# A change to a kernel

A Trainium2 kernel in raw Bass. Each change is traced through the code before it is run; then its result is given, and at the end why.

## The inputs

From the reference program:

~~~python
D_MODEL = 2048
BATCH = 1
SEQ = 256
DEPTH = 1
D_MIX = D_MODEL
D_SSD = D_MIX // 2
SSD_HEAD_DIM = 64
SSD_HEADS = D_SSD // SSD_HEAD_DIM
SSD_GROUPS = 2
SSD_HEADS_PER_GROUP = SSD_HEADS // SSD_GROUPS
SSD_STATE = 128
SSD_CONV = 5
SSD_CHUNK = 128
SSD_CONV_DIM = D_SSD + 2 * SSD_GROUPS * SSD_STATE
D_POOL = D_MIX - D_SSD
POOL_WINDOWS = (2, 4, 8, 16)
POOL_GROUPS = len(POOL_WINDOWS)
POOL_GROUP_DIM = D_POOL // POOL_GROUPS
D_IN_PROJ = D_SSD + SSD_CONV_DIM + 2 * SSD_HEADS + D_POOL
D_FF = 5632
FFN_CONV = 3
D_PLE = 256
EPS = 1e-6
F32 = jnp.float32
DEPTH_2 = 2
N_MIXERS = 2
N_FOX_LAYERS = (DEPTH_2 + 1) // 2
N_RET_LAYERS = DEPTH_2 // 2
FOX_HEAD_DIM = 128
FOX_HEADS = D_MODEL // FOX_HEAD_DIM
FOX_WIDTH = FOX_HEADS * FOX_HEAD_DIM
FOX_BLOCK = 128
FOX_IN_COLS = 4 * FOX_WIDTH + FOX_HEADS
RET_QK_DIM = 256
RET_HEADS = D_MODEL // RET_QK_DIM
RET_V_DIM = 2 * RET_QK_DIM
RET_QK_WIDTH = RET_HEADS * RET_QK_DIM
RET_V_WIDTH = RET_HEADS * RET_V_DIM
RET_CHUNK = 128
def setup_inputs(seed=0):
    out = dict(first_inputs(seed))
    for name, value in second_inputs(seed + 1).items():
        if name != "x":
            out[name + "_2"] = value
    return out
def setup_inputs(seed=0):
    import zlib
    import numpy as np
    out = dict(_drawn_inputs(seed))
    spreads = {}
    factors = {'mix_norm_pre': 2.675,
     'mix_norm_post': 3.727,
     'ssd_conv_b': 3.243,
     'ssd_norm': 5.015,
     'ffn_norm_pre': 3.505,
     'ffn_norm_post': 4.981,
     'ffn_conv_b': 5.13,
     'ple_norm_pre': 8.0,
     'ple_norm_post': 5.334,
     'fox_q_gain_2': 8.0,
     'fox_k_gain_2': 8.0,
     'ssd_d': 4.978}
    for name, (base, spread) in spreads.items():
        noise = np.random.default_rng([zlib.crc32(name.encode()), seed]).standard_normal(out[name].shape)
        drawn = base * np.exp(spread * noise) if base else spread * noise
        out[name] = __import__('jax').numpy.asarray(drawn.astype(out[name].dtype))
    for name, factor in factors.items():
        out[name] = (out[name] * factor).astype(out[name].dtype)
    return out
~~~

## The kernel

This version passes the check below. Parts that the changes do not touch are left out, as marked.

~~~python
import itertools
from collections import namedtuple
from contextlib import ExitStack
import numpy as np
import concourse.bass as bass
from concourse import mybir
F32 = mybir.dt.float32
FR = mybir.dt.float32r
ALU = mybir.AluOpType
ACT = mybir.ActivationFunctionType
AX = mybir.AxisListType.X
T = 256
D = 2048
KT = D // 128
# ... lines 15 to 17 left out
NHL = 5
AHEAD = 4
ALPHA = 4.0 ** 0.25
EARLY = 10
# ... lines 22 to 65 left out
def layout():
    uses, placed, count = [], [], {"tile": 0, "step": 0}
    def begin(kind, arg, operand, form="turned", cols=256):
# ... lines 69 to 75 left out
    def late(u, *step):
        place(u, 0, step)
    def use(b, mat, col, k0, n, first=True, last=True):
# ... lines 79 to 82 left out
    def block(kind, arg, operand, mat, col, ks, form="turned", cols=256):
        b = begin(kind, arg, operand, form, cols)
        for k0, n in ks:
            u = use(b, mat, col, k0, n, (k0, n) == ks[0], (k0, n) == ks[-1])
        return u
# ... lines 88 to 94 left out
        for i, (v, phase, v0, seq, step) in enumerate(placed):
# ... lines 96 to 106 left out
        for step in at_switch:
# ... lines 108 to 114 left out
    full = [(k, 4) for k in range(0, 16, 4)]
    nat = [(k, 2) for k in range(0, 16, 2)]
# ... lines 117 to 125 left out
    for c, col in ((8, 2048), (10, 2304), (0, 1024), (2, 1280), (4, 1536), (6, 1792)):
# ... lines 127 to 212 left out
    for c in range(0, 16, 2):
        if c == 0:
            first_two = side_by_side(*[("pgate", i, ("xa", 2), "w_ple_gate", 128 * i) for i in (0, 2)])
        e = first_two[c // 2] if c < 4 else block("pgate", c, ("xa", 2), "w_ple_gate", 128 * c, full,
# ... lines 217 to 222 left out
    flush(e)
    ends["pgate"] = e
    place(e, 4, ("res_rows", 2))
    for j in range(0, 16, 2):
        place(e + j // 4, 4, ("res", 2, j))
    place(e, 4, ("gains",))
    xa3 = ("xa", 3)
    for g in range(4):
# ... lines 231 to 258 stand in the diff
        for i in range(0, 11, 2):
            late(n + 22 + i // 2, "shift_tiles", layer, i)
        late(n + 28, "shift_last", layer)
        late(n + 25, "early_mean", layer, EARLY)
        late(n + 30, "early_mean", layer, EARLY + 2)
    n = len(uses)
    ends["fox_out"] = two_first("fox_out", ("fox",), "fox_w_out", full, 1, [], True)
    norm_steps(0, n)
    place(ends["fox_out"], 4, ("layer_norm", 0))
    xa4 = ("xa", 4)
    for half in range(2):
        for h in range(4 * half, 4 * half + 4):
            place(len(uses) - 1, 5, ("load_decay", h))
            block("rv", h, xa4, "ret_w_in", 2 * D + 512 * h, nat, "natural", 512)
            e = block("rq", h, xa4, "ret_w_in", 256 * h, full)
            late(e + 1, "rq_turn", h)
            e = block("rk", h, xa4, "ret_w_in", D + 256 * h, full)
            late(e + 1, "rk_turn", h)
            for n, step in enumerate(("ret_scores", "ret_values", "ret_sum", "ret_mean", "ret_centre", "ret_square")):
# ... lines 278 to 288 left out
    for u, _, _, _, step in sorted(placed, key=lambda p: p[:4]):
        at[u].append(step)
    return uses, at, ends
class Signal:
# ... lines 293 to 296 left out
    def both(self, *names):
        self.n += 1
        for name in names:
            assert name not in self.at, name
            self.at[name] = self.n
        return self.sem, 1
    def of(self, *name):
        return self.sem, self.known[name] if self.known else 1
    def now(self):
        return self.sem, self.n
# ... lines 307 to 311 left out
    def wait_ge(self, sem, n):
        if n > self.passed.get(sem.name, 0):
            self.engine.wait_ge(sem, n)
            self.passed[sem.name] = n
# ... lines 316 to 320 left out
def pieces_in_order(x):
# ... lines 322 to 327 left out
    flat = []
# ... lines 329 to 332 left out
def block_kernel(nc, a, out):
# ... lines 334 to 337 left out
    with ExitStack() as ctx:
# ... lines 339 to 346 left out
        S1 = sb("S1", [128, 16, T])
        S2 = sb("S2", [128, 16, T])
        par = sb("par", [128, NPAR])
        con = sb("con", [128, NCON])
        X = sb("X", [128, 1632])
# ... lines 352 to 355 left out
        sq = sb("sq", [128, 2, T])
        ev = sb("ev", [128, 6, T])
        sm = sb("sm", [128, 522])
        hot = sb("hot", [48, 16], FR)
        rows = sb("rows", [48, 2 * T], FR)
        bank = [ctx.enter_context(nc.psum_tensor(f"bank{i}", [128, 512], F32)) for i in range(8)]
# ... lines 362 to 368 left out
        names = ("piece_tile", "side", "w_high", "w_low", "x_high", "x_low", "squares", "act_evac", "act_val",
                 "vec_evac", "vec_val", "pool_val")
# ... lines 371 to 375 left out
        def cc(name):
            return con[:, CCOL[name]:CCOL[name] + (128 if name in ("ident", "ones") else 256)]
        def flat(ap):
            return ap.rearrange("p k t -> p (k t)")
        def f32(ap):
            return ap.bitcast(F32)
        ident, ones, up, lo = cc("ident"), cc("ones"), cc("tri_up"), cc("tri_lo")
        eps6, eps5, eps128 = sm[:, 516:517], sm[:, 517:518], sm[:, 518:519]
# ... lines 384 to 394 left out
        rowf = flat(S2[0:16, 8:10, :])
# ... lines 396 to 399 left out
        def conv_y(c, j):
            return ev[:, 2 * (CONV.index(c) % 2) + j, :]
        def pool_y(g, j):
            return ev[:, 2 * (g % 2) + j, :]
        def z_y(c, j):
            return ev[:, 2 * (c // 2 % 2) + j, :]
        s2 = flat(S2[:, :, :])
        gpad = [s2[:, 256 + 264 * i:256 + 264 * i + 258] for i in range(4)]
        gbuf = [s2[:, 1536 + 256 * i:1536 + 256 * i + 256] for i in range(4)]
        vbuf = [s2[:, 2560 + 256 * i:2560 + 256 * i + 256] for i in range(4)]
        pbuf = X[:, 0:512].rearrange("p (k t) -> p k t", k=2)
        def pgate_y(c, j):
            return ev[:, 2 * (c // 2 % 3) + j, :]
        q_t = [S1[:, i, :] for i in range(4)]
        k_t = [S1[:, 4 + i, :] for i in range(4)]
        g_t = [S1[:, 8 + i, :] for i in range(4)]
        v_t = flat(S1[:, 12:16, :]).rearrange("p (s c) -> p s c", s=2)
# ... lines 417 to 423 stand in the diff
        rk = [S2[:, 6 + i, :] for i in range(2)]
        rg = [S2[:, 8 + i, :] for i in range(4)]
        rv = flat(S2[:, 0:4, :]).rearrange("p (s c) -> p s c", s=2)
        ro = [S2[:, 12 + i, :] for i in range(4)]
        dec = [X[:, 384 * i:384 * i + 384] for i in range(2)]
        pt = [X[:, 768 + 384 * i:768 + 384 * i + 384] for i in range(2)]
        HELD = (ends["fox_out"] - 1, ends["fox_out"])
        BY_POOL = 4
# ... lines 432 to 434 left out
        def logs(w):
            return [sm[:, 192 + w * i:192 + w * i + w] for i in range(5)]
# ... lines 437 to 441 left out
        tile_of = {(s.block.kind, s.block.arg): s.block.tile for s in uses}
        by_act = {b.tile + j for b in {s.block for s in uses} if b.kind in ("ple", "fv", "rv") for j in range(b.tiles)}
        def emptied(n):
            return (act_evac if n in by_act else vec_evac).of("tile", n)
        def pieces(i):
            s = uses[i]
            r, hi, lo_ = [t[i % m][:, 0:s.n * s.cols] for t, m in ((raw, NRAW), (whi, NHL), (wlo, NHL))]
            if s.block.form == "stacked":
                both = whi[i % NHL][:, 0:2 * s.n * s.cols].rearrange("p (k c) -> p k c", k=s.n)
# ... lines 451 to 454 left out
        PRE = ("ffn_pre", "ple_pre", None)
# ... lines 456 to 501 left out
        def tensor_program(pe, q):
            def mm(o, w, x, start, stop=False):
                return pe.matmul(o, w, x, start=start, stop=stop, skip_group_check=True)
            def piece(u):
# ... lines 506 to 508 left out
                if b.form == "stacked":
                    n, both = b.tile, whi[u % NHL][:, 0:2 * s.n * s.cols].rearrange("p (k c) -> p k c", k=s.n)
# ... lines 511 to 520 left out
                for k in range(s.n):
                    x = operand(b.operand, s.k0 + k)
                    q.wait_ge(*x_low.of(*b.operand, s.k0 + k))
                    for j in range(b.tiles):
                        n = b.tile + j
                        B = bank[n % 4]
# ... lines 527 to 554 left out
            for u in range(-1, N):
                if u >= 0:
                    piece(u)
                for step, *k in at[u]:
# ... lines 559 to 606 left out
                    elif step == "decay":
                        h, = k
                        B = bank[4 + h % 2]
# ... lines 610 to 633 left out
                    elif step == "res_rows":
# ... lines 635 to 643 left out
                        m.then_inc(*side("res_sums", r))
                        q.wait_ge(*vec_val.of("res_rows", r))
                        q.wait_ge(*(vec_val.of("res", r - 1, 15) if r else act_evac.of("args", 15)))
                        for t in range(2):
                            m = mm(bank[5][:, 128 * t:128 * t + 128], rsn[:, t:t + 1].broadcast_to((128, 128)), ident,
                                   t == 0, t == 1)
                        m.then_inc(*side("res_factor", r))
                    elif step == "forget_turn":
                        q.wait_ge(*vec_evac.of("tile", tile_of["forget", 0]))
                        q.wait_ge(*act_evac.of("z_norm", 1))
                        for t in range(2):
                            m = pe.transpose(bank[7][:, 32 * t:32 * t + 32], ev[0:32, 4, 128 * t:128 * t + 128],
                                             ident[0:32, 0:32])
                        m.then_inc(*side("forget_turn"))
                    elif step == "forget_sums":
                        q.wait_ge(*vec_val.of("forget"))
                        q.wait_ge(*act_evac.of("h_factor", 1))
                        mm(bank[6][:, 0:16], up[:, 0:128], fz[:, 0:16], True)
                        mm(bank[6][:, 16:32], ones, fz[:, 0:16], False)
# ... lines 663 to 711 stand in the diff
                    elif step == "attend":
# ... lines 713 to 722 stand in the diff
                        l, = k
                        q.wait_ge(*pool_val.of("tile_sum", l, EARLY - 1))
                        q.wait_ge(*(act_evac.of("ret_norm", 7) if l else vec_val.of("soft_in", 14)))
                        mm(bank[4][:, 0:T], ones, acc[:, :], True, True).then_inc(*side("shift", l))
                    elif step == "early_mean":
                        l, first = k
                        if first == EARLY:
                            q.wait_ge(*(act_evac.of("ret_values", 7, 1) if l else vec_val.of("soft_in", 15)))
                        for j in (first, first + 1):
                            q.wait_ge(*vec_val.of("shifted", l, j))
                            mm(bank[5][:, 0:T], ones, S2[:, j, :], j == EARLY)
                    elif step == "layer_norm":
                        l, = k
                        q.wait_ge(*pool_val.of("square_sum", l, KT - 3))
                        q.wait_ge(*(act_evac.of("ret_values", 7, 1) if l else vec_val.of("attended", 15)))
                        mm(bank[6][:, 0:T], ones, acc[:, :], True)
                        for j in (KT - 2, KT - 1):
                            q.wait_ge(*vec_evac.of("last", l, j))
                            m = mm(bank[5][:, 0:T], ones, S2[:, j, :], False, j == KT - 1)
# ... lines 742 to 746 left out
                    elif step == "ret_scores":
                        h, = k
                        B = bank[4]
# ... lines 750 to 756 left out
                    elif step == "ret_values":
# ... lines 758 to 760 left out
                        for i in range(2):
                            B = bank[5 + i]
# ... lines 763 to 781 left out
        def scalar_program(act, q):
# ... lines 783 to 796 left out
            def operand_high(r, j):
                q.wait_ge(*(vec_val if j < 2 else pool_val).of("h", r, j))
                q.wait_ge(*piece_tile.of("used", XA_FREE[r]))
                scale = pc(PRE[r], j) if PRE[r] else 1.0
                act.activation(xa[:, j, 0:T], hT[:, j, :], ACT.Copy, scale=scale).then_inc(*x_high("xa", r + 1, j))
            for u in range(-1, N):
                if 0 <= u < N - AHEAD and u not in HELD:
                    split(u + AHEAD)
                for step, *k in at[u]:
                    if step == "start":
                        q.wait_ge(par_in, 16)
                        for j in range(KT):
                            q.wait_ge(x_in[j // 4], 16)
                            act.activation(xa[:, j, 0:T], hT[:, j, :], ACT.Copy,
                                           scale=pc("mix_pre", j)).then_inc(*x_high("xa", 0, j))
# ... lines 812 to 823 left out
                    elif step == "h_factor":
                        r, = k
                        q.wait_ge(*vec_val.of("eps"))
                        if r < 0:
                            q.wait_ge(*side.of("h_column", r))
                            act.activation(rsn[:, :], bank[4][:, 0:2], ACT.Sqrt, scale=1.0 / D,
                                           bias=eps6).then_inc(*act_evac("h_column", r))
# ... lines 831 to 833 left out
                        act.activation(rs[:, :], bank[5 if r < 0 else 6][:, 0:T], ACT.Sqrt, scale=1.0 / D,
                                       bias=eps6).then_inc(*act_evac("h_factor", r))
                    elif step == "conv_taps" and k[1] == 0:
                        c, _, _ = k
                        for j in range(2):
# ... lines 839 to 842 left out
                            act.activation(conv_y(c, j), conv_pad(c, j)[:, 0:T], ACT.Identity, scale=pc("conv_w", 5 * (c + j)),
                                           bias=pc("conv_b", c + j)).then_inc(*act_val("tap", c, j))
# ... lines 845 to 888 left out
                    elif step == "pool_out_split":
                        g, = k
                        for j in range(2):
                            q.wait_ge(*vec_evac.of("tile", tile_of["pool_out", g] + j))
                            act.activation(xb[:, 8 + 2 * g + j, 0:T], ev[:, 4 + j, :], ACT.Copy,
                                           scale=pc("pool_scale", 2 * g + j)).then_inc(*x_high("xb", 8 + 2 * g + j))
# ... lines 895 to 906 left out
                    elif step == "z_norm":
# ... lines 908 to 911 left out
                        act.activation(rs2[:, :], bank[7][:, 0:T], ACT.Sqrt, scale=1.0 / 512,
                                       bias=eps6).then_inc(*act_evac("z_norm", g))
# ... lines 914 to 928 left out
                    elif step == "res_rows":
                        r, = k
                        q.wait_ge(*side.of("res_sums", r))
                        act.activation(rsn[:, :], bank[4][:, 0:2], ACT.Sqrt, scale=1.0 / D,
                                       bias=eps6).then_inc(*act_evac("res_rows", r))
# ... lines 934 to 974 left out
                    elif step == "pgate_square":
                        for i in (k[0], k[0] + 1):
                            q.wait_ge(*(pool_val.of("sum", 2, i - 2) if i >= 2 else side.of("res_sums", 1)))
                            q.wait_ge(*vec_val.of("product", i))
                            act.activation(sq[:, i % 2, :], S1[:, i, :], ACT.Square).then_inc(*squares("sum", 2, i))
                    elif step == "fv":
                        g = k[0].arg
                        for j in range(2):
                            n = k[0].tile + j
                            q.wait_ge(*(side.of("attend", 4 * g - 1) if g else pool_val.of("h", 2, KT - 1)))
                            q.wait_ge(*piece_tile.of("tile", n))
                            act.activation(v_t[:, j, :], bank[n % 4][:, :], ACT.Copy).then_inc(*act_evac("tile", n))
                    elif step == "fgate_silu":
                        g, i = k
                        for j in range(2):
                            q.wait_ge(*vec_evac.of("tile", tile_of["fgate", (g, i)] + j))
                            q.wait_ge(*(x_low.of("fox", 4 * g - 4 + i + j) if g else pool_val.of("h", 2, KT - 1)))
                            act.activation(g_t[i + j], ev[:, i + j, :], ACT.Silu).then_inc(*act_val("fgate", g, i + j))
                    elif step == "forget_turn":
# ... lines 994 to 1039 stand in the diff
                        q.wait_ge(*vec_val.of("soft_max", h, 0))
                        act.activation(p[:, 0:128], p[:, 0:128], ACT.Exp, bias=s[:, 0:1],
                                       accum_out=s[:, 2:3]).then_inc(*act_val("soft_exp", h, 0))
                        q.wait_ge(*vec_val.of("soft_max", h, 1))
                        act.activation(p[:, 128:384], p[:, 128:384], ACT.Exp, bias=s[:, 1:2],
                                       accum_out=s[:, 3:4]).then_inc(*act_val("soft_exp", h, 1))
# ... lines 1046 to 1051 stand in the diff
                        q.wait_ge(*vec_val.of("attended", h))
                        act.activation(xb[:, h, 0:T], g_t[h % 4], ACT.Copy).then_inc(*x_high("fox", h))
                    elif step == "shift":
                        l, = k
                        q.wait_ge(*side.of("shift", l))
                        q.wait_ge(*(vec_val.of("centre", 7, 3) if l else vec_evac.of("tile", tile_of["pgate", 14] + 1)))
                        act.activation(rs[:, :], bank[4][:, 0:T], ACT.Copy,
                                       scale=1.0 / (128 * EARLY)).then_inc(*act_evac("shift", l))
                    elif step == "shift_tiles":
                        l, first = k
                        for j in range(max(first - 2, 0), first):
                            q.wait_ge(*vec_val.of("shifted", l, j))
                            if l == 0:
                                q.wait_ge(*side.of("attend", 15))
                                q.wait_ge(*x_low.of("fox", 15))
                            act.activation(S1[:, j, :], S2[:, j, :], ACT.Square).then_inc(*squares("norm", l, j))
                    elif step in ("fox_out", "ret_out1"):
                        l = int(step == "ret_out1")
                        for j in range(2):
                            i = k[0].arg + j
                            if EARLY <= i < KT - 2:
                                q.wait_ge(*vec_val.of("shifted", l, i))
                                act.activation(S1[:, i, :], S2[:, i, :], ACT.Square).then_inc(*squares("norm", l, i))
# ... lines 1075 to 1081 stand in the diff
                        l, = k
                        q.wait_ge(*side.of("mean", l))
                        q.wait_ge(*vec_evac.of("last", l, KT - 1))
                        act.activation(rs[:, :], bank[5][:, 0:T], ACT.Copy, scale=1.0 / D).then_inc(*act_evac("mean", l))
                        q.wait_ge(*vec_val.of("variance", l))
                        act.activation(rs2[:, :], rs2[:, :], ACT.Sqrt, bias=eps5).then_inc(*act_val("root", l))
                        if l == 0:
                            split(HELD[0] + AHEAD)
                        for j in range(KT + 1):
                            if j < KT:
                                q.wait_ge(*vec_val.of("normed", l, j))
                                act.activation(hT[:, j, :], S2[:, j, :], ACT.Identity, scale=pc("ln_g", 16 * l + j),
                                               bias=pc("ln_b", 16 * l + j)).then_inc(*act_val("h_normed", l, j))
                            if j and l == 0:
                                q.wait_ge(*piece_tile.of("used", ends["fox"]))
                                q.wait_ge(*act_val.of("h_normed", 0, j - 1))
                                act.activation(xa[:, j - 1, 0:T], hT[:, j - 1, :], ACT.Copy).then_inc(*x_high("xa", 4, j - 1))
# ... lines 1099 to 1132 left out
                    elif step == "ret_mean":
# ... lines 1134 to 1136 left out
                        act.activation(rs[:, :], bank[7][:, 0:T], ACT.Copy,
                                       scale=1.0 / 512).then_inc(*act_evac("ret_mean", h))
# ... lines 1139 to 1147 left out
                    elif step == "ret_norm":
# ... lines 1149 to 1151 left out
                        act.activation(rs2[:, :], bank[4][:, 0:T], ACT.Sqrt, scale=1.0 / 512,
                                       bias=eps6).then_inc(*act_evac("ret_norm", h))
# ... lines 1154 to 1158 left out
        def vector_program(dve, q):
            def tt(o, x, y, op):
                return dve.tensor_tensor(o, x, y, op)
            def stt(o, x, s, y, op0, op1):
                return dve.scalar_tensor_tensor(out=o, in0=x, scalar=s, in1=y, op0=op0, op1=op1)
# ... lines 1164 to 1168 left out
            def add_halves(o, b):
                return dve.tensor_reduce(o, halves(b), AX, ALU.add)
# ... lines 1171 to 1203 left out
            for u in range(-1, N):
                if 0 <= u < N - AHEAD and u not in HELD:
                    split(u + AHEAD)
                for step, *k in at[u]:
# ... lines 1208 to 1460 left out
                    elif step == "pgate_product":
                        c, = k
                        q.wait_ge(*pool_val.of("h_sum", 1, KT - 1))
                        for j in range(2):
                            q.wait_ge(*act_evac.of("tile", tile_of["ple", c] + j))
                            q.wait_ge(*act_val.of("pgate", c + j))
                            tt(S1[:, c + j, :], pgate_y(c, j), S2[:, c + j, :],
                               ALU.mult).then_inc(*vec_val("product", c + j))
                    elif step == "gains":
                        tt(gains, pc("q_gain"), pc("k_gain"), ALU.mult).then_inc(*vec_val("gains"))
                    elif step == "forget":
                        n = k[0].tile
                        q.wait_ge(*vec_val.of("product", KT - 1))
                        q.wait_ge(*piece_tile.of("tile", n))
                        add_halves(ev[0:32, 4, :], bank[n % 4][0:32, :]).then_inc(*vec_evac("tile", n))
                    elif step == "forget_turn":
                        q.wait_ge(*side.of("forget_turn"))
                        add_stacked(fz, bank[7], 16).then_inc(*vec_val("forget", "sum"))
                        q.wait_ge(*vec_val.now())
                        for t in range(2):
                            m = tt(fz[:, 16 * t:16 * t + 16], fz[:, 16 * t:16 * t + 16], pc("b_f", 0, 16), ALU.add)
                        m.then_inc(*vec_val("forget", "z"))
                        r = logs_of("forget", 32)
                        stt(fz, fz, 0.0, r, ALU.min, ALU.subtract).then_inc(*vec_val("forget"))
                    elif step == "forget_sums":
                        q.wait_ge(*side.of("forget_sums"))
                        dve.tensor_copy(cn, bank[6][:, 0:32]).then_inc(*vec_val("forget_sums"))
# ... lines 1488 to 1494 stand in the diff
                        for j in range(2):
                            n = k[0].tile + j
                            q.wait_ge(*(act_val.of("fgate", g - 1, i + j) if g else vec_val.of("product", KT - 1)))
# ... lines 1498 to 1541 stand in the diff
                        q.wait_ge(*vec_val.of("soft_masked", h, 1))
                        dve.tensor_reduce(s[:, 1:2], p[:, 128:384], AX, ALU.max,
                                          negate=True).then_inc(*vec_val("soft_max", h, 1))
                    elif step == "soft_scale":
                        h, = k
                        p, s = P[h % 2], stat[h % 2]
                        q.wait_ge(*act_val.of("soft_exp", h, 1))
                        dve.reciprocal(s[:, 4:6], s[:, 2:4]).then_inc(*vec_val("soft_inverse", h))
                        q.wait_ge(*vec_val.now())
                        ts(p[:, 0:128], p[:, 0:128], s[:, 4:5], None, ALU.mult)
                        ts(p[:, 128:384], p[:, 128:384], s[:, 5:6], None, ALU.mult).then_inc(*vec_val("soft", h))
                    elif step == "attend":
                        h, = k
                        q.wait_ge(*act_val.of("fgate", h // 4, h % 4))
                        q.wait_ge(*side.of("attend", h))
                        tt(g_t[h % 4], bank[6][:, 0:T], g_t[h % 4], ALU.mult).then_inc(*vec_val("attended", h))
                    elif step == "attend_split":
# ... lines 1559 to 1702 left out
            def tt(o, x, y, op):
                return pool.tensor_tensor(o, x, y, op)
# ... lines 1705 to 1892 left out
def kernel(**inputs):
# ... lines 1894 to 1898 left out
    def col(v, n=1):
# ... lines 1900 to 1931 left out
~~~

## The check

Each version is built for the chip and then run in the instruction-level simulator with its race detector on. The run must end, and the outputs must be finite and agree with the reference within bounds. A version can fail by a data race, a semaphore race, a deadlock, NaN or inf, wrong values, a read of memory that it has not written, or a refusal by the build. The simulator fills memory that was never written with NaN and refuses most reads of bytes that still belong to an earlier tile.

## Change 1, to the kernel above

~~~diff
--- before.py
+++ after.py
@@ -231,28 +231,31 @@
         def gates(i):
             e = block("fgate", (g, i), xa3, "fox_w_in", 3 * D + 512 * g + 128 * i, full)
             late(e + 1, "fgate_silu", g, i)
-        if g:
-            gates(0)
-        block("fv", g, xa3, "fox_w_in", 2 * D + 512 * g, nat, "natural", 512)
+        def values():
+            block("fv", g, xa3, "fox_w_in", 2 * D + 512 * g, nat, "natural", 512)
+        def queries_keys():
+            for w, col in (("fq", 0), ("fk", D)):
+                e = block(w, g, xa3, "fox_w_in", col + 512 * g, nat, "natural", 512)
+                late(e + 1, w + "_norm", g)
+                late(e + 3, w + "_turn", g)
+            for i, n in enumerate((4, 5, 7, 8)):
+                for step in ("scores", "soft", "soft_exp", "soft_scale", "turn_p", "attend", "attend_split"):
+                    late(e + n, step, 4 * g + i)
+                    n += 1
+        if g < 3:
+            values()
         if g == 0:
             e = block("forget", 0, xa3, "fox_w_in", 4 * D, [(0, 16)], "stacked", cols=16)
             late(e + 1, "forget_turn")
             late(e + 3, "forget_sums")
+        if g < 3:
             gates(0)
-        if g < 3:
-            gates(2)
-        for i in (0, 2):
-            e = block("fq", (g, i), xa3, "fox_w_in", 512 * g + 128 * i, full)
-            late(e + 1, "fq_total", g, i)
-            late(e + 2, "fq_norm", g, i)
-            e = block("fk", (g, i), xa3, "fox_w_in", D + 512 * g + 128 * i, full)
-            late(e + 1, "fk_total", g, i)
-            late(e + 2, "fk_norm", g, i)
-            for j in range(2):
-                for n, step in enumerate(("scores", "soft", "soft_exp", "soft_scale", "turn_p", "attend", "attend_split")):
-                    late(e + 3 + j + n, step, 4 * g + i + j)
-        if g == 3:
-            gates(2)
+            queries_keys()
+        else:
+            queries_keys()
+            values()
+            gates(0)
+        gates(2)
     ends["fox"] = len(uses) - 1
     def norm_steps(layer, n):
         late(n + 21, "shift", layer)
@@ -417,7 +420,11 @@
         P = [X[:, 384 * i:384 * i + 384] for i in range(2)]
         PT = [X[:, 768 + 384 * i:768 + 384 * i + 384] for i in range(2)]
         cn, fz, gains = sm[:, 0:32], sm[:, 32:64], sm[:, 519:520]
-        qf = [sm[:, 360 + 2 * i:362 + 2 * i] for i in range(4)]
+        qkn = {"fq": flat(S2[:, 0:4, :]).rearrange("p (s c) -> p s c", s=2),
+               "fk": flat(S2[:, 4:8, :]).rearrange("p (s c) -> p s c", s=2)}
+        qk_t = {"fq": flat(S1[:, 0:4, :]), "fk": flat(S1[:, 4:8, :])}
+        qk_f = {"fq": sm[:, 352:360], "fk": sm[:, 360:368]}
+        qk_sq = [flat(sq[:, :, :]), flat(ev[:, 4:6, :])]
         stat = [sm[:, 400 + 8 * i:408 + 8 * i] for i in range(2)]
         rr = [ev[:, 4, :], ev[:, 5, :]]
         rq = [S2[:, 4 + i, :] for i in range(2)]
@@ -663,49 +670,42 @@
                         mm(bank[6][:, 16:32], up[:, 0:128], fz[:, 16:32], False, True).then_inc(*side("forget_sums"))
                         mm(bank[7][0:16, 0:256], fz[:, 0:16], up[:, 0:256], True)
                         mm(bank[7][0:16, 128:256], fz[:, 16:32], up[:, 0:128], False, True).then_inc(*side("forget_rows"))
-                    elif step == "fq_total":
-                        g, i = k
-                        for j in range(2):
-                            if i:
-                                q.wait_ge(*(act_evac.of("fq_norm", g, 1) if j else act_evac.of("forget_row", 4 * g + 1)))
-                            elif g:
-                                q.wait_ge(*(act_evac.of("turn_p", 4 * g - 1) if j else vec_val.of("attended", 4 * g - 1)))
-                            else:
-                                q.wait_ge(*vec_val.of("forget_rows"))
-                            q.wait_ge(*squares.of("fq", g, i + j))
+                    elif step in ("fq_turn", "fk_turn"):
+                        w, (g,) = step[:2], k
+                        if w == "fk":
+                            q.wait_ge(*act_evac.of("fq_turn", g, 1))
+                        elif g:
+                            q.wait_ge(*vec_val.of("attended", 4 * g - 1))
+                            q.wait_ge(*act_evac.of("turn_p", 4 * g - 1))
+                        else:
+                            q.wait_ge(*vec_val.of("forget_sums"))
+                            q.wait_ge(*vec_val.of("forget_row"))
+                        for t in range(2):
+                            q.wait_ge(*vec_evac.of("tile", tile_of[w, g] + t))
+                        for i in range(4):
                             for t in range(2):
-                                m = mm(bank[6 + j][:, t:t + 1], sq[:, j, 128 * t:128 * t + 128], ones[:, 0:1], True, True)
-                            m.then_inc(*side("fq_total", g, i + j))
-                    elif step == "fk_total":
-                        g, i = k
-                        for j in range(2):
-                            q.wait_ge(*squares.of("fk", g, i + j))
-                            if g or i:
-                                q.wait_ge(*vec_val.of("soft_in", 4 * g + i - 2 + j))
-                            else:
-                                q.wait_ge(*(vec_val.of("res", 2, 15) if j else act_evac.of("res_rows", 2)))
-                            mm(bank[4 + j][:, 0:T], ones, sq[:, j, :], True, True).then_inc(*side("fk_total", g, i + j))
+                                o = 256 * (i % 2) + 128 * t
+                                m = pe.transpose(bank[6 + i // 2][:, o:o + 128], qkn[w][:, t, 128 * i:128 * i + 128], ident)
+                            if i % 2:
+                                m.then_inc(*side(w + "_turn", g, i // 2))
                     elif step == "scores":
                         h, = k
                         g, i, j = h // 4, h % 4, h % 2
-                        q.wait_ge(*act_evac.of("fk_norm", g, i))
-                        q.wait_ge(*vec_val.of("fk", g, i))
+                        q.wait_ge(*act_evac.of("fk_turn", g, i // 2))
+                        q.wait_ge(*vec_val.of("forget_rows"))
+                        if h >= 2:
+                            q.wait_ge(*vec_val.of("soft_in", h - 2))
+                        else:
+                            q.wait_ge(*(vec_val.of("res", 2, 15) if j else act_evac.of("res_rows", 2)))
                         B = bank[4 + j]
                         mm(B[:, 0:128], q_t[i][:, 0:128], k_t[i][:, 0:128], True)
-                        mm(B[:, 128:384], q_t[i][:, 128:256], k_t[i][:, :], False, True).then_inc(*side("scores", h))
-                        q.wait_ge(*vec_val.of("forget_rows"))
-                        if i == 0:
-                            q.wait_ge(*act_evac.of("fq_norm", g, 0))
-                        elif i == 2:
-                            q.wait_ge(*vec_val.of("attended", h - 1))
-                        else:
-                            q.wait_ge(*act_evac.of("forget_row", h - 1))
-                        mm(bank[6][:, 0:256], hot[:, h:h + 1].broadcast_to((48, 128)), rows[:, 0:256], True,
-                           True).then_inc(*side("forget_row", h))
+                        mm(B[:, 128:384], q_t[i][:, 128:256], k_t[i][:, :], False)
+                        mm(B[:, 0:384], hot[:, h:h + 1].broadcast_to((48, 128)), rows[:, 0:384], False,
+                           True).then_inc(*side("scores", h))
                     elif step == "turn_p":
                         h, = k
                         q.wait_ge(*vec_val.of("soft", h))
-                        q.wait_ge(*(act_evac.of("turn_p", h - 1) if h % 4 else act_evac.of("fq_norm", h // 4, 3)))
+                        q.wait_ge(*(act_evac.of("turn_p", h - 1) if h % 4 else act_evac.of("fk_turn", h // 4, 1)))
                         for n in range(3):
                             m = pe.transpose(bank[7][:, 128 * n:128 * n + 128], P[h % 2][:, 128 * n:128 * n + 128], ident)
                         m.then_inc(*side("turn_p", h))
@@ -713,10 +713,8 @@
                         h, = k
                         w, c = h % 2, slice(128 * (h % 4), 128 * (h % 4) + 128)
                         q.wait_ge(*act_evac.of("turn_p", h))
-                        if w:
-                            q.wait_ge(*vec_val.of("attended", h - 1))
-                        else:
-                            q.wait_ge(*(act_evac.of("forget_row", h + 1) if h % 4 else act_evac.of("fq_norm", h // 4, 2)))
+                        q.wait_ge(*act_evac.of("tile", tile_of["fv", h // 4] + 1))
+                        q.wait_ge(*(vec_val.of("attended", h - 1) if h % 4 else act_evac.of("fk_turn", h // 4, 0)))
                         mm(bank[6][:, 0:256], v_t[:, 0, c], PT[w][:, 0:256], True)
                         mm(bank[6][:, 128:256], v_t[:, 1, c], PT[w][:, 256:384], False, True).then_inc(*side("attend", h))
                     elif step == "shift":
@@ -994,46 +992,36 @@
                         logs_of("forget", fz, 32)
                     elif step == "forget_sums":
                         q.wait_ge(*vec_val.of("forget_row"))
-                        act.activation(rows[0:16, 0:T], rowf[:, 0:T], ACT.Copy).then_inc(*act_val("forget_rows"))
-                    elif step == "fq":
-                        g, i = k[0].arg
-                        for j in range(2):
-                            if i:
-                                q.wait_ge(*side.of("fk_total", g, j))
-                            else:
-                                q.wait_ge(*(side.of("fk_total", g - 1, 2 + j) if g else side.of("res_sums", 2)))
-                            q.wait_ge(*vec_evac.of("tile", k[0].tile + j))
-                            act.activation(sq[:, j, :], q_t[i + j], ACT.Square).then_inc(*squares("fq", g, i + j))
-                    elif step == "fk":
-                        g, i = k[0].arg
-                        for j in range(2):
-                            q.wait_ge(*side.of("fq_total", g, i + j))
-                            q.wait_ge(*vec_evac.of("tile", k[0].tile + j))
-                            act.activation(sq[:, j, :], k_t[i + j], ACT.Square).then_inc(*squares("fk", g, i + j))
-                    elif step == "fq_norm":
-                        g, i = k
-                        for j in range(2):
-                            q.wait_ge(*side.of("fq_total", g, i + j))
-                            if g:
-                                q.wait_ge(*vec_val.of("soft_in", 4 * g - 4 + i + j))
-                            act.activation(qf[i + j], bank[6 + j][:, 0:2], ACT.Sqrt,
-                                           bias=eps128).then_inc(*act_evac("fq_norm", g, i + j))
-                    elif step == "fk_norm":
-                        g, i = k
-                        for j in range(2):
-                            q.wait_ge(*side.of("fk_total", g, i + j))
-                            if i:
-                                q.wait_ge(*vec_val.of("fk", g, j))
-                            elif g:
-                                q.wait_ge(*vec_val.of("fk", g - 1, 2 + j))
-                            act.activation(rr[j], bank[4 + j][:, 0:T], ACT.Sqrt, scale=1.0 / 128,
-                                           bias=eps6).then_inc(*act_evac("fk_norm", g, i + j))
-                    elif step == "scores":
-                        h, = k
-                        q.wait_ge(*side.of("forget_row", h))
-                        if h >= 2:
-                            q.wait_ge(*side.of("attend", h - 2))
-                        act.activation(PT[h % 2][:, 0:T], bank[6][:, 0:T], ACT.Copy).then_inc(*act_evac("forget_row", h))
+                        act.activation(rows[0:16, 0:128], rowf[:, 0:128], ACT.Copy)
+                        act.activation(rows[0:16, 128:384], rowf[:, 0:T], ACT.Copy).then_inc(*act_val("forget_rows"))
+                    elif step in ("fq", "fk"):
+                        g = k[0].arg
+                        if g == 0 and step == "fq":
+                            q.wait_ge(*side.of("res_sums", 2))
+                            q.wait_ge(*vec_val.of("product", KT - 1))
+                            q.wait_ge(*side.of("forget_turn"))
+                        for t in range(2):
+                            n = k[0].tile + t
+                            q.wait_ge(*piece_tile.of("tile", n))
+                            if g or step == "fk":
+                                q.wait_ge(*(vec_val.of("fk_sum", g - 1, t) if step == "fq" else vec_val.of("fq_sum", g, t)))
+                            act.activation(qk_sq[t], bank[n % 4][:, :], ACT.Square).then_inc(*squares(step, g, t))
+                    elif step in ("fq_norm", "fk_norm"):
+                        w, (g,) = step[:2], k
+                        q.wait_ge(*vec_val.of(w + "_sum", g, 1))
+                        act.activation(qk_f[w], qk_f[w], ACT.Sqrt, scale=1.0 if w == "fq" else 1.0 / 128,
+                                       bias=eps128 if w == "fq" else eps6).then_inc(*act_val(w + "_norm", g))
+                    elif step in ("fq_turn", "fk_turn"):
+                        w, (g,) = step[:2], k
+                        if g:
+                            q.wait_ge(*side.of("scores", 4 * g - 1))
+                        else:
+                            q.wait_ge(*pool_val.of("h", 2, KT - 1))
+                        q.wait_ge(*vec_val.of("gains"))
+                        for i in range(2):
+                            q.wait_ge(*side.of(w + "_turn", g, i))
+                            act.activation(qk_t[w][:, 512 * i:512 * i + 512], bank[6 + i][:, :], ACT.Copy,
+                                           scale=gains if w == "fk" else 1.0).then_inc(*act_evac(w + "_turn", g, i))
                     elif step == "soft_exp":
                         h, = k
                         p, s = P[h % 2], stat[h % 2]
@@ -1046,6 +1034,8 @@
                     elif step == "turn_p":
                         h, = k
                         q.wait_ge(*side.of("turn_p", h))
+                        if h >= 2:
+                            q.wait_ge(*side.of("attend", h - 2))
                         act.activation(PT[h % 2][:, 0:384], bank[7][:, 0:384], ACT.Copy).then_inc(*act_evac("turn_p", h))
                     elif step == "attend_split":
                         h, = k
@@ -1075,7 +1065,7 @@
                                 if i == KT - 3:
                                     act.activation(spare, eps5, ACT.Sqrt)
                             elif i >= KT - 2:
-                                q.wait_ge(*(pool_val.of("ret_square", 7, 2 + j) if l else side.of("fk_total", 3, 2 + j)))
+                                q.wait_ge(*(pool_val.of("ret_square", 7, 2 + j) if l else vec_val.of("fk_sum", 3, 0)))
                                 q.wait_ge(*vec_evac.of("last", l, i))
                                 act.activation(sq[:, j, :], S2[:, i, :], ACT.Square).then_inc(*squares("norm", l, i))
                     elif step == "layer_norm":
@@ -1488,7 +1478,8 @@
                         q.wait_ge(*side.of("forget_rows"))
                         ts(rowf[:, 0:T], bank[7][0:16, 0:T], -1.0, None, ALU.mult).then_inc(*vec_val("forget_row"))
                         q.wait_ge(*act_val.of("forget_rows"))
-                        tt(rows[32:48, 0:T], rowf[:, 0:T], f32(rows[0:16, 0:T]),
+                        tt(rows[32:48, 0:128], rowf[:, 0:128], f32(rows[0:16, 0:128]), ALU.subtract)
+                        tt(rows[32:48, 128:384], rowf[:, 0:T], f32(rows[0:16, 128:384]),
                            ALU.subtract).then_inc(*vec_val("forget_rows"))
                     elif step == "fgate":
                         g, i = k[0].arg
@@ -1498,44 +1489,36 @@
                             q.wait_ge(*piece_tile.of("tile", n))
                             add_halves(ev[:, i + j, :], bank[n % 4]).then_inc(*vec_evac("tile", n))
                     elif step in ("fq", "fk"):
-                        g, i = k[0].arg
-                        for j in range(2):
-                            n = k[0].tile + j
-                            q.wait_ge(*(side.of("scores", 4 * g - 4 + i + j) if g else pool_val.of("h", 2, KT - 1)))
+                        g = k[0].arg
+                        for t in range(2):
+                            q.wait_ge(*squares.of(step, g, t))
+                            dve.tensor_reduce(qk_f[step][:, 4 * t:4 * t + 4],
+                                              qk_sq[t].rearrange("p (h c) -> p h c", h=4), AX,
+                                              ALU.add).then_inc(*vec_val(step + "_sum", g, t))
+                    elif step in ("fq_norm", "fk_norm"):
+                        w, (g,) = step[:2], k
+                        q.wait_ge(*act_val.of(w + "_norm", g))
+                        dve.reciprocal(qk_f[w], qk_f[w]).then_inc(*vec_val(w + "_factor", g))
+                        q.wait_ge(*vec_val.now())
+                        for t in range(2):
+                            n = tile_of[w, g] + t
+                            if g:
+                                q.wait_ge(*side.of(w + "_turn", g - 1, 1))
+                            f = qk_f[w][:, 4 * t:4 * t + 4].rearrange("p (h o) -> p h o", o=1).broadcast_to((128, 4, 128))
                             q.wait_ge(*piece_tile.of("tile", n))
-                            add_halves((q_t if step == "fq" else k_t)[i + j], bank[n % 4]).then_inc(*vec_evac("tile", n))
-                    elif step == "fq_norm":
-                        g, i = k
-                        for i in (i, i + 1):
-                            q.wait_ge(*act_evac.of("fq_norm", g, i))
-                            dve.reciprocal(qf[i], qf[i]).then_inc(*vec_val("fq", g, i))
-                    elif step == "fk_norm":
-                        g, i = k
-                        q.wait_ge(*vec_val.of("gains"))
-                        for j in range(2):
-                            q.wait_ge(*act_evac.of("fk_norm", g, i + j))
-                            dve.reciprocal(rr[j], rr[j]).then_inc(*vec_val("fk_root", g, i + j))
-                            q.wait_ge(*vec_val.now())
-                            stt(k_t[i + j], k_t[i + j], gains, rr[j], ALU.mult, ALU.mult).then_inc(*vec_val("fk", g, i + j))
+                            tt(qkn[w][:, t, :].rearrange("p (h c) -> p h c", h=4),
+                               bank[n % 4][:, :].rearrange("p (h c) -> p h c", h=4), f,
+                               ALU.mult).then_inc(*vec_evac("tile", n))
                     elif step == "soft":
                         h, = k
-                        p, s, B, r = P[h % 2], stat[h % 2], bank[4 + h % 2], PT[h % 2]
-                        mask, f = cc("mask_qk"), qf[h % 4]
+                        p, s, B, mask = P[h % 2], stat[h % 2], bank[4 + h % 2], cc("mask_qk")
                         if h >= 2:
                             q.wait_ge(*side.of("turn_p", h - 2))
-                        q.wait_ge(*vec_val.of("fq", h // 4, h % 4))
                         q.wait_ge(*side.of("scores", h))
-                        q.wait_ge(*act_evac.of("forget_row", h))
-                        stt(p[:, 0:128], B[:, 0:128], f[:, 0:1], r[:, 0:128], ALU.mult,
-                            ALU.add).then_inc(*vec_val("soft_half", h))
-                        stt(p[:, 128:384], B[:, 128:384], f[:, 1:2], r[:, 0:256], ALU.mult,
-                            ALU.add).then_inc(*vec_val("soft_in", h))
-                        q.wait_ge(*vec_val.of("soft_half", h))
-                        stt(p[:, 0:128], p[:, 0:128], cn[:, h:h + 1], mask[:, 128:256], ALU.add,
+                        stt(p[:, 0:128], B[:, 0:128], cn[:, h:h + 1], mask[:, 128:256], ALU.add,
                             ALU.add).then_inc(*vec_val("soft_masked", h, 0))
-                        q.wait_ge(*vec_val.of("soft_in", h))
-                        stt(p[:, 128:384], p[:, 128:384], cn[:, 16 + h:17 + h], mask, ALU.add,
-                            ALU.add).then_inc(*vec_val("soft_masked", h, 1))
+                        stt(p[:, 128:384], B[:, 128:384], cn[:, 16 + h:17 + h], mask, ALU.add,
+                            ALU.add).then_inc(*vec_val.both(("soft_in", h), ("soft_masked", h, 1)))
                         q.wait_ge(*vec_val.of("soft_masked", h, 0))
                         dve.tensor_reduce(s[:, 0:1], p[:, 0:128], AX, ALU.max,
                                           negate=True).then_inc(*vec_val("soft_max", h, 0))
~~~

### Trace

1. Hunks in order.
 - Layout: `fq` and `fk` become "natural" 512-column blocks, one each per g. Attention steps go to offsets 4, 5, 7, 8 after the fk end. For g = 3 the order becomes queries/keys, values, gates(0), gates(2).
 - Buffers: `qf` goes. `qkn` (S2 0:8), `qk_t` (S1 0:8), `qk_f` (sm 352:368) and `qk_sq` (sq, and ev 4:6) arrive.
 - PE: the totals are replaced by transposes into banks 6 and 7. The forget row becomes a third matmul into bank 4/5, and attend gains a wait on the fv tile.
 - ACT: `rows` is written to column 384, squares come from PSUM, the turns are evacuated, and turn_p waits attend h-2. The fox_out square waits `fk_sum`, 3, 0.
 - DVE: second half of `rows`, sums, factors, normalised copies, and a shorter soft step.

2. Normalisation arithmetic. Tile t holds 128 tokens by 4 heads × 128. The sum goes to `qk_f[...][:, 4*t:4*t+4]`, and the broadcast of the same slice to (128, 4, 128) scales each head. For q, 1/sqrt(sum + eps128) folds in the 1/sqrt(128). For k, the scale is 1/128 with eps6. `gains` multiplies per partition after the transpose, when partitions are channels. The values agree with the old formula.

3. Does the score accumulation hold in one bank? The first matmul has start True on 0:128 and clears the bank's bits. The second writes 128:384 with clear bits, so it overwrites. The third, `rows[:, 0:384]` with start False, finds all 384 columns set and adds. This follows the Trainium skill's PSUM page on `first_mm` and `has_written`. 384 fp32 is 1536 bytes, inside the 2 KiB bank.

4. Row contents: columns 0:128 hold keys 0:128 for query tile 0, and columns 128:384 hold keys 0:256 for query tile 1, matching the layout of B. Rows 32:48 hold the remainder over the same columns. Are rows 16:32, columns 256:384, initialised? `rows` is 512 wide and its initial fill stands in omitted lines, so nothing is concluded. PE order to scores is closed by `vec_val.of("forget_rows")`.

5. New squares, first trip (g = 0, fq). ACT waits `res_sums` 2 for sq, and `product` KT-1 and `forget_turn` for ev 4:6. The fk square waits `fq_sum` g, t; at g = 1 the fq square waits `fk_sum` 0, t. Every overwrite of `qk_sq` follows its DVE read. The last user, the fox_out square into sq, waits `fk_sum` 3, 0, which covers sq because `qk_sq[0]` is sq.

6. `qkn` on S2 0:8: the earlier readers are the PLE products, covered through the ACT wait on `product` KT-1 and then `squares`. For g > 0, DVE waits `side.of(w + "_turn", g - 1, 1)`. `rowf` is S2 8:10, so it does not overlap. S1 0:8 is written by ACT after `pool_val` h, 2, 15, or after scores 4g-1.

7. Banks 6 and 7. At g = 0, fq_turn waits `forget_sums` and `forget_row`, the two DVE reads. fk_turn waits ACT's fq_turn, 1, which follows evacuation 0 on the same engine and `passed` ordering. For g > 0 the waits are `attended` 4g-1 and `turn_p` 4g-1. The first attend of a group waits fk_turn, 0; the first turn_p waits fk_turn, 1.

8. Main tiles in banks 0 to 3: can PE run out? Per group with g < 3, the blocks have two tiles each. The fq tiles are released by fq_norm at its end + 1. The gates(2) pair, four tiles later, begins after fk, eight uses on. No stall there.

9. Program order for g < 3. Let e be the fk end. `nat` has 8 uses and `full` has 4. gates(2) takes e+1..e+4, with silu at e+5. The next fv takes e+5..e+12. Head i = 3 begins at e+8: soft_exp e+10, turn_p e+12, attend e+13. ACT's fv for g+1 waits attend 4g+3. PE reaches e+13 with pieces split at e+9, and needs ACT's turn_p at e+12 and DVE's `attended` 4g+2 at e+12. That turn_p has phase 0; the phase of the fv step is in omitted lines, so this order is not settled by print. At g < 3 gates(0) precede fq, so fgate 0 and 1 are ready for attend at e+9 and e+10, and fgate 2 and 3 at e+5 precede e+12 and e+13.

10. Now g = 3, where `queries_keys()` comes before `values()` and `gates(0)`. fk ends at e. Values take e+1..e+8, gates(0) e+9..e+12, gates(2) e+13..e+16. Head 12 starts at n = 4: scores e+4, soft e+5, soft_exp e+6, soft_scale e+7, turn_p e+8, attend e+9. PE attend waits `act_evac` of the fv tile, whose last piece is e+8, so PE can issue it.

11. Does DVE's attend at e+9 have its gate? It runs `q.wait_ge(*act_val.of("fgate", h // 4, h % 4))`, here fgate 3, 0. That is incremented by ACT's `fgate_silu`, placed by `late(e + 1, "fgate_silu", g, i)` with that block's end e+12, hence at e+13. ACT first waits `vec_evac.of("tile", tile_of["fgate", (g, i)] + j)`. That increment belongs to DVE's own "fgate" step, `add_halves(ev[:, i + j, :], ...)`, which waits for the tile finished by piece e+12.

12. DVE runs `for u in range(-1, N)` and the steps of `at[u]` in order. At e+9 it stops on fgate 3, 0. Its evacuation of that gate tile comes at e+12 or later, behind the stopped wait. ACT cannot increment before that evacuation. DVE → ACT → DVE is a closed cycle.

13. Could the wait be skipped or already satisfied? `wait_ge` skips only if `passed` is at least n. Fgate 3, 0 is numbered in ACT program order at e+13, after soft_exp 12 at e+6 and after soft_exp 15 at e+10, and DVE has waited for no later `act_val` name by e+9. Could a move of steps help? `flush(e)` is printed after pgate, before the fox group; none is printed within it. The omitted placement lines show no visible shift.

14. Did the old code avoid this? It called gates(0) first for g = 3. gates(2) ended at e+4 with silu at e+5, before attend of head 14 at e+8. The moved block is what opens the cycle. Heads 14 and 15 have the same fault: attend at e+12 and e+13 against silu at e+17.

15. Weighing. The arithmetic, PSUM bits and buffer reuse trace clean. Open points are the initial fill of rows 16:32 and the phase of the fv step. The g = 3 cycle does not depend on timing: the vector queue waits for a gate that it must itself evacuate later. The forecast is that the run stops in the last head group, as a deadlock.

Verdict before the run: it deadlocks (chance of passing: 5 in 100).

### Result

The version deadlocked.

~~~text
DeadlockException: Deadlock detected!
simulate(): machine quiescent with 46 timeline(s) still parked — deadlock:
  core 0 I-11041: parked on SemWait { wait: SyncWait { sync_type: semaphore, id: 127, ant_name: Some("s_vec_val"), wait_mode: sem_ge_imm, wait_value: Some(552), wait_reg: None }, receive_overhead_ns: 29 }
  core 0 I-1
~~~

## Trying a fix

Steps 10 to 12 and 14 found it: at `g == 3` the Vector queue's `attend` wait for head 12 precedes its own evacuation of `fgate` (3, 0). The message's cut list shows a `s_vec_val` wait for 552; its engine and name cannot be recounted from print. Repair: keep gates after queries/keys, but move `values()` before them.

~~~diff
--- before.py
+++ after.py
@@ -243,6 +243,5 @@
                     late(e + n, step, 4 * g + i)
                     n += 1
-        if g < 3:
-            values()
+        values()
         if g == 0:
             e = block("forget", 0, xa3, "fox_w_in", 4 * D, [(0, 16)], "stacked", cols=16)
@@ -254,5 +253,4 @@
         else:
             queries_keys()
-            values()
             gates(0)
         gates(2)
~~~

With fk ending at e, the gate pairs now end at e+4 and e+8, their silu steps stand at e+5 and e+9, and the attends at e+9, e+10, e+12 and e+13 follow. Values keep the earlier groups' position. Eight uses remain before `fox_out`; its likely interleaved last k pieces, from e+15, follow `attend_split` at e+14. The unseen fill of `rows` beyond column 256 and left-out placement phases remain risks. Chance of passing: 75 in 100.

The patched version passed the check.

The run confirms that a rearrangement of calls, with the waits unchanged, ends the deadlock in the simulator; the patched version was not run on a chip. It cures the fault and adds no wait. It gives up part of the changed order at `g == 3`: eight uses instead of sixteen separate fk from `fox_out`. The interleaving behind e+15 was a guess at left-out lines, and the pass does not show that order.

## Why change 1 failed

A queue passes its waits in program order, so no wait may depend on a later step of the same queue. This comes from the code's loops and from the per-engine instruction streams in the Trainium skill's architecture page. Before the change, the attends of the last group stood after the silu steps of their gates. A chip would hang too; the skill's page on debugging hangs lists unsatisfiable waits as a cause (not run).

The trace in hindsight. The forecast was right. Steps 11 and 12 decided it.

Step 8 is false at "the blocks have two tiles each": for g = 0 the "forget" step evacuates a single tile, `n = k[0].tile`. Step 9 is false for g = 2 at "The next fv takes e+5..e+12": in the failing version the fq block of g = 3 takes those uses and the fv block follows fk, so that part of the trace holds only for g = 0 and 1. Neither slip touches the cycle.

Step 12 left out nearer waits: ACT already parks at e+10 in "attend_split", and PE in the attend of head 13. The second fault in step 14, silu at e+17 against attends at e+12 and e+13, is real; in the patched version that silu stands at e+9.

Placement of the "fgate" and "fv" steps rested on left-out lines. The patched version's pass settles the doubt over the fv order for g < 3, and the fill of `rows`, for the simulator.

To carry over. When blocks of a hand-ordered schedule are moved, recompute for each group, the special last one above all, the slot of every producing step against its consumer. Check whether the waiting queue must itself run a later step that feeds the wait.
